# A change to a kernel

A Trainium2 kernel in raw Bass. Each change is traced through the code before it is run; then its result is given, and at the end why.

## The inputs

From the reference program:

~~~python
D_MODEL = 1024
BATCH = 1
SEQ = 256
DEPTH = 2
N_A_LAYERS = DEPTH // 2
N_B_LAYERS = DEPTH - N_A_LAYERS
PLE_DIM = 256
DN_ALPHA = (2.0 * DEPTH) ** 0.25
DN_BETA = (8.0 * DEPTH) ** -0.25
NORM_EPS = 1e-5
ML_HEADS = 8
ML_QK_DIM = D_MODEL // (2 * ML_HEADS)
ML_V_DIM = D_MODEL // ML_HEADS
ML_CHUNK = 64
ML_Q_END = ML_HEADS * ML_QK_DIM
ML_K_END = 2 * ML_HEADS * ML_QK_DIM
ML_V_END = ML_K_END + ML_HEADS * ML_V_DIM
ML_I_END = ML_V_END + ML_HEADS
ML_F_END = ML_I_END + ML_HEADS
ML_IN_COLS = ML_F_END + D_MODEL
MLA_HEADS = 8
MLA_NOPE_DIM = 128
MLA_ROPE_DIM = 64
MLA_V_DIM = 128
MLA_KV_RANK = 256
MLA_Q_RANK = 384
ROPE_THETA = 10000.0
ATTN_BLOCK = 128
PEER_HEADS = 8
PEER_N_KEYS = 128
PEER_N_EXPERTS = PEER_N_KEYS * PEER_N_KEYS
PEER_KEY_DIM = 256
PEER_HALF = PEER_KEY_DIM // 2
PEER_TOPK = 16
PEER_BLOCK = 128
DEPTH_2 = 1
HEAD_DIM = 64
NSA_HEADS = 8
NSA_KV_GROUPS = 2
NSA_REP = NSA_HEADS // NSA_KV_GROUPS
SB_HEADS = 8
CMP_BLOCK = 32
CMP_STRIDE = 16
def setup_inputs(seed=0):
    out = dict(first_inputs(seed))
    for name, value in second_inputs(seed + 1).items():
        if name != "x":
            out[name + "_2"] = value
    return out
def setup_inputs(seed=0):
    import zlib
    import numpy as np
    out = dict(_drawn_inputs(seed))
    spreads = {}
    factors = {'a_hn_g': 3.9,
     'kv_norm_g': 7.589,
     'b_q_norm_g': 8.0,
     'cmp_pos_k_2': 194.782,
     'cmp_pos_v_2': 24.387}
    for name, (base, spread) in spreads.items():
        noise = np.random.default_rng([zlib.crc32(name.encode()), seed]).standard_normal(out[name].shape)
        drawn = base * np.exp(spread * noise) if base else spread * noise
        out[name] = __import__('jax').numpy.asarray(drawn.astype(out[name].dtype))
    for name, factor in factors.items():
        out[name] = (out[name] * factor).astype(out[name].dtype)
    return out
~~~

## The kernel

This version passes the check below. Parts that the changes do not touch are left out, as marked.

~~~python
import math
from contextlib import ExitStack
import numpy as np
import concourse.bass as bass
from concourse import mybir
F32 = mybir.dt.float32
U32 = mybir.dt.uint32
I32 = mybir.dt.int32
ALU = mybir.AluOpType
ACT = mybir.ActivationFunctionType
AX = mybir.AxisListType.X
P = 128
D = 1024
T = 256
TB = T // P
# ... lines 16 to 37 left out
UNIT_BASE = tuple(sum(len(u) for u in UNIT_HEADS[:r]) for r in range(WINDOWS + 1))
UNITS = len(PAIRED)
CHOICES = UNIT_BASE[WINDOWS]
HD = 64
NCMP, CW = 15, 16
FF = 2816
FC = FF // P
SCALE = 1.0 / math.sqrt(HD)
SLOPES = [2.0 ** (-8.0 * (i + 1) / H) for i in range(H)]
FAR = 1e33
NEG = -1e30
ADA_COLS = (0, 1, 2, 3, 6, 7, 8, 9, 4, 5)
ADA_POOL = ADA_COLS[7:]
ADA_GATES = (10, 11)
SLOT = 4096
NW = 4
X_MIX, X_PEER, X_PLE = 1, 2, 3
X_LAYER = 3
X_HYBRID = DEPTH * X_LAYER + 1
SUM_SLOTS = ("sum", "move", "turn", "stats", "sqrt", "apply")
PLE_SLOTS = ("turn x", "move x", "gate 0a", "gate 0b", "gate 1a", "gate 1b", "product", "add")
MLA_SLOTS = ("turn x", "move x", "ckv", "cq a", "cq b", "kr", "rms", "rms sqrt", "rms scale", "turn c", "move c", "kn",
             "kvv", "q 0", "q 1", "move q", "rope")
NA = 4
ATT_SLOTS = NA + 7
OUT_SLOTS = ("out 0a", "out 0b", "out 1a", "out 1b", "add", "sqrt", "apply")
USTEPS = 5
CHOOSE_FROM = 5
PQ_SLOTS = CHOOSE_FROM + USTEPS * UNITS + 2
FIRST_UNITS = UNIT_BASE[2] - 1
FIRST_SLOTS = USTEPS * FIRST_UNITS + 6
RMS_SLOTS = ("rms", "rms sqrt", "rms apply")
NEXT_SLOTS = len(SUM_SLOTS) + len(PLE_SLOTS) + len(MLA_SLOTS) + ATT_SLOTS + len(OUT_SLOTS) + 2 + PQ_SLOTS
HYBRID = (dict(nsa=(9, 11, 13, 15), sb=(17, 22), ya=26, yb=30, n=33, pair=1),
          dict(nsa=tuple(range(9, 17)), sb=tuple(range(17, 21)), ya=26, yb=28, n=31, pair=2))
MIX_SLOTS = ("out 0a", "out 0b", "out 1a", "out 1b", "add", "sqrt", "apply", "turn", "move")
FGROUPS = tuple(tuple(range(c, min(c + 4, FC))) for c in range(0, FC, 4))
FFN_SLOTS = sum(2 * -(-len(g) // 2) for g in FGROUPS) + 2
DOWN_FIRST = 3
LAST_SLOTS = len(SUM_SLOTS) + len(PLE_SLOTS) + len(RMS_SLOTS) + HYBRID[0]["n"] + len(MIX_SLOTS) + FFN_SLOTS
NSA_HEADS = (((0, 1, 2, 3), (4, 5, 6, 7)), ((0, 2), (5, 7), (4, 6), (1, 3)))
# ... lines 79 to 85 stand in the diff
    done = 0
    for k in range(GROUPS):
        if k == 0:
            for _ in range(lead):
                next(slots)
                done += 1
        head(k)
        upto = min(n, lead + -(-(k + 1) * (n - lead) // over))
        while done < upto:
            next(slots)
            done += 1
        tail(k)
    assert done == n and next(slots, None) is None, (window, done, n)
def weave_parts(window, slots, head, tail):
    n, lead, over = PLAN[window]
    done = 0
    for k in range(GROUPS):
        if k == 0:
            for _ in range(lead):
                while next(slots) is None:
                    pass
                done += 1
        head(k)
        upto = min(n, lead + -(-(k + 1) * (n - lead) // over))
        first = True
        while done < upto:
            if next(slots) is not None:
                done += 1
            if first:
                tail(k)
                first = False
        if first:
            tail(k)
    assert done == n and next(slots, None) is None, (window, done, n)
def build(nc, a, out, dbg=None):
    with ExitStack() as ctx:
        program(nc, a, out, ctx, dbg or {})
def program(nc, a, out, ctx, dbg):
    def sb(name, shape, dt=F32):
        return ctx.enter_context(nc.sbuf_tensor(name, shape, dt))
    sems = {}
# ... lines 127 to 135 left out
    yt = sb("y_tok", [P, TB, D])
# ... lines 137 to 213 left out
    ada_part_in = [yt[:, i, :].rearrange("p (k n) -> p k n", k=2) for i in range(2)]
# ... lines 215 to 225 left out
    for tb in range(TB):
        c = carve(yt[:, 1 - tb, :])
# ... lines 228 to 246 left out
    N = dict(cb=c(TB, H, CW), cdist=c(TB, CW), dist=c(T), maskS=c(T), keep=c(T), vcm=c(H, HD), hid=c(2, CW),
             hidv=c(2, 4, CW), kc=c(2, CW), ga=c(24), w2=c(3, HD), m8=c(8), rv=c(2), cE=c(H, CW), cPT=c(P),
             cmx=c(H), csm=c(H), crc=c(H), mod=c(4, KC), bada=c(4, KC), ng=c(2, KC), gs=c(2, KC), posc=c(2, 16),
             kcv=c(4, T))
# ... lines 251 to 261 left out
    N.update(g1=zs[:, 0:D], g2=zs[:, D:2 * D])
    free_x = xT[:, :, P:T]
    b0.update(E=[free_x[:, 0:4, :], free_x[:, 4:8, :]], z=[zt[0]], t=[zt[1]], lk=[zt[2]], z1=[zt[3]])
    c = carve(yt[:, 1, :])
# ... lines 266 to 278 left out
    def _(pe):
# ... lines 280 to 311 left out
        def ada_load(j):
            i = nw[0]
            nw[0] += 1
            rec = dict(kind="w", src=rows(a["w_ada_2"][0], j * 512, 512), slot=i % NW, i=i, kc=KC, n=512, p=P, done=None)
            loads.append(rec)
            ada_order.append(j)
            ada_at[j] = (i % NW, 16 * (i // NW + 1), rec)
        def ada_sum(j):
            slot, _, rec = ada_at[j]
            pe.wait_ge(sem("ada_part"), ada_order.index(j) + 1)
            o = open_(f"ada{j}")
            close(mm(o[:, :], ones[:, :], ring[:, slot, (KC - 1) * 512:KC * 512]), f"ada{j}")
            last_use(rec, f"ada{j}")
        def aux(dst, src, key, after=None):
# ... lines 326 to 380 left out
        for nm, c0 in (("q", 0), ("k", H * QK)):
            w, rec = take(rows(win, c0, 512), KC, 512)
            for j in ADA_COLS[0:1] if nm == "q" else ADA_COLS[1:3]:
                ada_load(j)
            for ch in range(4):
                featT(f"{nm}{ch}", w, xT, slice(ch * P, (ch + 1) * P), KC)
                if nm == "k" and ch == 1:
                    ada_sum(ADA_COLS[0])
# ... lines 389 to 391 left out
        for tb in range(TB):
# ... lines 393 to 401 left out
        ada_sum(ADA_COLS[1])
        for half in range(2):
            w, rec = take(rows(win, A_V + half * 512, 512), KC, 512)
            for j in ADA_COLS[3:5] if half == 0 else ADA_COLS[5:6]:
                ada_load(j)
            for tb in range(TB):
                tok(f"v_{tb}_{half}", xT, w, cols(tb), 512, KC)
                if half == 0:
                    ada_sum(ADA_COLS[2 + tb])
            last_use(rec, f"v_1_{half}")
        ada_sum(ADA_COLS[4])
# ... lines 413 to 429 left out
        for tb in range(TB):
# ... lines 431 to 434 left out
        for h in range(H):
# ... lines 436 to 438 left out
            if h in (1, 2):
# ... lines 440 to 442 left out
                if half == 1:
                    ada_load(ADA_COLS[6])
            if h == 0:
                ada_sum(ADA_COLS[5])
# ... lines 447 to 450 left out
        for tb in range(TB):
            transposes("hT", hv, KC, tb, sem("h_ready"), tb + 1)
        for tb in range(TB):
# ... lines 454 to 456 left out
        def out0(tb, half, ks=range(KC)):
# ... lines 458 to 462 left out
        ada_sum(ADA_COLS[6])
# ... lines 464 to 526 left out
        def no_head(k):
            pass
        def sum_slots(l, tb):
# ... lines 530 to 540 left out
            for half in range(2):
                nm = f"pt{l}_{tb}_{half}"
                o = open_(nm)
                for k in range(4):
                    ins = nc.tensor.transpose(o[:, k * P:(k + 1) * P],
                                              yt[:, tb, half * 512 + k * P:half * 512 + (k + 1) * P], ident[:, :])
# ... lines 547 to 549 left out
            yield "sqrt"
# ... lines 551 to 570 left out
        def mla_slots(tb):
# ... lines 572 to 593 left out
            yield "rms sqrt"
            yield "rms scale"
            pe.wait_ge(sem("c_ready"), tb + 1)
            for nm, c0, n in ((f"ckvT_{tb}", 0, 2), (f"cqT_{tb}", KV_RANK, 3)):
                o = open_(nm)
                for k in range(n):
                    ins = nc.tensor.transpose(o[:, k * P:(k + 1) * P], yt[:, tb, c0 + k * P:c0 + (k + 1) * P],
# ... lines 601 to 685 left out
        def out_slots(tb):
# ... lines 687 to 697 left out
            yield "sqrt"
# ... lines 699 to 742 left out
                key_w["out"] = take(rows(a["w_out_2"][0], half * 512, 512), KC, 512)
            if half == 0 and part == 0:
                pe.wait_ge(sem("yT"), 2 * tb + 2)
            w, rec = key_w["out"]
            nm = f"mix2_{tb}_{half}"
            tok(nm, B[tb]["yT"], w, slice(0, P), 512, KC, ks=range(4 * part, 4 * part + 4))
            if part == 1:
                last_use(rec, nm)
        def gate_spread():
            for half in range(2):
                nm = f"g1_{half}"
                o = open_(nm)
                for c in range(4):
                    k = half * 4 + c
                    ins = mm(o[:, c * P:(c + 1) * P], adac[:, 4, k:k + 1].broadcast_to([P, P]), ident[:, :])
                close(ins, nm)
        def mix_slots():
            for half in range(2):
                for part in range(2):
                    out_piece(0, half, part)
                    if (half, part) == (0, 0):
                        b, k = place["bO_0"]
                        aux(N["g1"], a["bg1"], "hyb_gates", (bank_full[b], k + 1))
                        pe.wait_ge(sem("columns"), 1)
                        gate_spread()
                    yield f"out {half}{'ab'[part]}"
            yield "add"
            yield "sqrt"
            yield "apply"
            transposes("xT7", yt, KC, 0, xn_ready[0], 2)
            yield "turn"
            yield "move"
        def ffn_slots(tb):
            await_T("xT7", tb)
            for g, chs in enumerate(FGROUPS):
                n = len(chs) * P
                for nm, w_dram in ((f"fg{tb}_{g}", a["w_ffn_gate_2"][0]), (f"fu{tb}_{g}", a["w_ffn_up_2"][0])):
                    w, rec = take(rows(w_dram, chs[0] * P, n), KC, n)
                    o = open_(nm)
                    for e in range(len(chs)):
                        ins = feat(o, e * P, w, xT, slice(e * P, (e + 1) * P), range(KC), KC, cols(tb))
                        if e % 2 == 1:
# ... lines 785 to 790 stand in the diff
        down_n = [0]
        down_w = {}
        def down(tb, name, g, half, first, last):
            nm = f"{name}_{half}"
            chs = FGROUPS[g]
            if half == 0:
                pe.wait_ge(sem(f"hid{tb}"), g + 1)
                down_w[0] = take(a["w_ffn_down_2"][0][chs[0] * P:(chs[-1] + 1) * P, :].rearrange("(k p) n -> p k n", p=P),
                                 len(chs), D)
            w, rec = down_w[0]
            o = open_(nm) if g == first else bank(nm)
            held.add(place[nm][0])
            for k in range(len(chs)):
                ins = mm(o[:, :], B[tb]["hid"][:, chs[k], :], w[:, k, half * 512:half * 512 + 512],
                         g == first and k == 0, g == last and k == len(chs) - 1)
            if g == last:
                close(ins, nm)
                held.discard(place[nm][0])
                if half == 1:
                    last_use(rec, nm)
            elif half == 1:
                down_n[0] += 1
                ins.then_inc(sem("down_used"), 1)
                rec["done"] = (sem("down_used"), down_n[0])
        def down_first():
            for g in range(DOWN_FIRST):
                for half in range(2):
                    down(0, "dnA", g, half, 0, DOWN_FIRST - 1)
                    yield
        def hybrid_slots(tb):
            plan, X = HYBRID[tb], B[tb]
            w_in = a["w_in_2r"]
            n = (tb + 1) * P
            nsa_heads, sb_heads = NSA_HEADS[tb], SB_HEADS[tb]
            ng = len(nsa_heads)
            pend = {}
            touched = set()
            def rows_of(h):
                return slice((h % 2) * HD, (h % 2) * HD + HD)
            def key_rows(h):
                return slice(h // 4 * HD, h // 4 * HD + HD)
# ... lines 832 to 956 left out
                    open_(nm)
                w, rec = pend["mg"]
                for e in (2 * part, 2 * part + 1):
                    ins = feat(bank(nm), e * P, w, xT, slice(e * P, (e + 1) * P), range(KC), KC, cols(tb))
                if part == 1:
                    close(ins, nm)
                    last_use(rec, nm)
            def merge(nm, w_dram, src, half):
                if half == 0:
                    pend[nm] = take(rows(w_dram, 0, D), 4, D)
                w, rec = pend[nm]
                name = f"{nm}_{tb}_{half}"
                o = open_(name)
                for e in range(4):
                    ins = feat(o, e * P, w, src, slice((half * 4 + e) * P, (half * 4 + e + 1) * P), range(4), 4,
                               slice(0, P))
                close(ins, name)
                if half == 1:
                    last_use(rec, name)
            def compress():
                nm = f"cp_{tb}"
                o = open_(nm)
                ck = X["ckin"].rearrange("p v l g n -> p (v l g n)")
                for kv in range(2):
                    w, rec = take(a[f"cmp_w1_{'kv'[kv]}_2"][0].rearrange("(l p) m -> p l m", p=P), 16, P)
                    if kv == 0:
                        pe.wait_ge(sem("ckin_ready"), 2 * tb + 2)
                    for l in range(16):
                        q = l % 4
                        c0 = (kv * 16 + (l - 1 if q == 3 else l)) * 16
                        ins = mm(o[32 * q:32 * q + 32, kv * P:(kv + 1) * P], ck[:, c0:c0 + 32], w[:, l, :],
                                 kv == 0 and l < 4, kv == 1 and l >= 12)
                    if kv == 0:
                        ins.then_inc(sem("cmp_used"), 1)
                        rec["done"] = (sem("cmp_used"), tb + 1)
                close(ins, nm)
                last_use(rec, nm)
            def gather_compressed():
                moved(pe, f"cp_{tb}")
                for kv in range(2):
                    nm = f"ch{kv}_{tb}"
# ... lines 998 to 1007 stand in the diff
                for g, s in enumerate(plan["sb"]):
                    if i == s + 3:
                        bL(g)
                for gs in paired(plan["nsa"], 0, False):
                    nS(gs)
                for gs in paired(plan["sb"], 0, False):
                    bS(gs)
                if i == 19:
                    cO()
                for gs in paired(plan["nsa"], 6, True):
                    nO(gs)
                for gs in paired(plan["sb"], 6, True):
                    bO(gs)
                if i == 0:
                    transposes("xT6", yt, KC, tb, xn_ready[tb], 1)
                if i == 2:
                    await_T("xT6", tb)
                for nm, c0, s in (("cmp", 512, 2), ("nq", 0, 4), ("kk", 1024, 6), ("bq", 1816, 12), ("bk", 2328, 14)):
                    if i in (s, s + 1):
                        proj(nm, c0, i - s)
                if i == 7:
                    compress()
                if i == 9:
                    gather_compressed()
                if i == 10:
                    w, rec = take(rows(w_in, 1536, 280), KC, 280)
                    tok(f"vv_{tb}", xT, w, cols(tb), 280, KC)
                    last_use(rec, f"vv_{tb}")
                if i == 11:
                    moved(pe, f"ch0_{tb}")
                    moved(pe, f"ch1_{tb}")
                    nm = f"kc_{tb}"
                    o = open_(nm)
                    close(mm(o[:, 0:2 * CW], N["w2"][:, 0:2, :].rearrange("p a b -> p (a b)"),
                             N["hid"].rearrange("p g n -> p (g n)")), nm)
                    nm = f"vc_{tb}"
                    o = open_(nm)
                    close(mm(o[:, 0:HD], N["hidv"].rearrange("p g r n -> p (g r n)"), N["w2"][:, 2, :]), nm)
                if i == 13:
                    moved(pe, f"kc_{tb}")
                    for e in range(2):
                        open_(f"cS{e}_{tb}")
                    for x in range(4):
                        for e in range(2):
                            nm = f"cS{e}_{tb}"
                            r = slice(e * HD, e * HD + HD)
                            ins = mm(bank(nm)[:, x * CW:(x + 1) * CW], X["qT"][r, x, :], N["kc"][r, e, :])
                            if x == 3:
                                close(ins, nm)
                if i == 16:
                    pend["bv"] = take(rows(w_in, 2840, 512), KC, 512)
                if i in (16, 17):
                    w, rec = pend["bv"]
                    tok(f"bv_{tb}", xT, w, cols(tb), 512, KC, ks=range(4 * (i - 16), 4 * (i - 16) + 4))
                    if i == 17:
                        last_use(rec, f"bv_{tb}")
                        pe.wait_ge(sem("cprobs"), tb + 1)
                        nm = f"cT_{tb}"
                        o = open_(nm)
                        close(nc.tensor.transpose(o[:, 0:P], N["cE"].rearrange("p h n -> p (h n)"), ident[:, :]), nm)
                if 18 <= i < 26:
                    mg((i - 18) // 2, i % 2)
                for half in range(2):
                    if i == plan["ya"] + half:
                        moved(pe, f"nO_{tb}")
                        merge("ya", a["w_proj_a_2"][0], X["oaT"], half)
# ... lines 1074 to 1081 stand in the diff
            yield from ple_slots(1, 0)
            yield from RMS_SLOTS
            yield from hybrid_slots(0)
            yield from mix_slots()
            yield from ffn_slots(0)
        for r, slots in enumerate((first_slots(), next_slots(0), next_slots(1), last_slots())):
            start(r)
            weave(r, slots, no_head, row_tail(r))
        fill = down_first()
        for nm in sum_slots(1, 1):
            if nm == "sum":
                next(fill)
            if nm == "turn":
                for _ in range(3):
                    next(fill)
        for nm in ple_slots(1, 1):
            if nm == "gate 1b":
                next(fill)
        aux(lnp[:, 0, :], a["nfg"], "lnp", (x_ready[1], X_LAYER + X_PEER))
        for nm in hybrid_slots(1):
            if nm == "hybrid 0":
                next(fill)
                aux(N["g2"], a["bg2"], "hyb_gates")
        for half in range(2):
            for part in range(2):
                out_piece(1, half, part)
        for g in range(DOWN_FIRST, len(FGROUPS)):
            for half in range(2):
                down(0, "dnB", g, half, DOWN_FIRST, len(FGROUPS) - 1)
        transposes("xT7", yt, KC, 1, xn_ready[1], 2)
        for _ in ffn_slots(1):
            pass
        for g in range(len(FGROUPS)):
            for half in range(2):
                down(1, "dn", g, half, 0, len(FGROUPS) - 1)
    @block.sync
    def _(sp):
        sp.dma_start(xT[:, :, :], a["xTin"].rearrange("(k p) t -> p k t", p=P)).then_inc(sem("xT_loaded"), 16)
        done_of = {}
        for r in loads:
            if r["kind"] == "w":
# ... lines 1123 to 1132 left out
        for tb in range(TB):
            sp.wait_ge(sem("out_ready"), tb + 1)
            sp.dma_start(out[tb * P:(tb + 1) * P, :], yt[:, tb, :]).then_inc(sem("out_done"), 16)
        sp.wait_ge(sem("out_done"), 16 * TB)
    @block.gpsimd
    def _(pool):
        step = Steps(pool, "pool_step")
# ... lines 1140 to 1159 left out
        for (l, i), at in SPREAD_AT.items():
# ... lines 1161 to 1247 left out
    def _(act):
        step = Steps(act, "act_step")
# ... lines 1250 to 1259 left out
        def sqrt(n):
            nsq[0] += 1
            act.wait_ge(sem("var_ready"), nsq[0])
            f(sdv[:, 0:n], var[:, 0:n], ACT.Sqrt).then_inc(sem("sd_ready"), 1)
# ... lines 1264 to 1289 left out
        sqrt(16)
# ... lines 1291 to 1294 left out
        for tb in range(TB):
            evac_T("hT", A["hT"], tb)
        sqrt(1)
# ... lines 1298 to 1326 left out
        def sum_slots(l, tb):
            yield "sum"
            act.wait_ge(sem("chosen"), UNIT_BASE[min(l * TB + tb + 2, WINDOWS)])
            for half in range(2):
                evac(f"pe{l}_{tb}_{half}", yt[:, tb, half * 512:half * 512 + 512], whole)
# ... lines 1332 to 1334 left out
            sqrt(1)
            yield "sqrt"
            yield "apply"
        def ple_slots(l, tb):
            def gate(half):
                evac(f"pg{l}_{tb}_{half}", yt[:, tb, half * 512:half * 512 + 512], whole, fn=ACT.Tanh, scale=0.5)
# ... lines 1341 to 1351 left out
        def mla_slots(tb):
# ... lines 1353 to 1355 left out
            act.dma_start(yt[:, tb, 640:1024], a["qng"]).then_inc(sem("mla_par"), 16)
            yield "move x"
            yield "ckv"
            evac(f"ckv_{tb}", yt[:, tb, 0:KV_RANK], lambda ps: ps[:, 0:KV_RANK])
            yield "cq a"
            yield "cq b"
            evac(f"cq_{tb}", yt[:, tb, KV_RANK:640], lambda ps: ps[:, 0:Q_RANK])
# ... lines 1363 to 1367 left out
            sqrt(2)
            yield "rms sqrt"
# ... lines 1370 to 1403 left out
        def out_slots(tb):
# ... lines 1405 to 1409 left out
            sqrt(1)
            yield "sqrt"
# ... lines 1412 to 1429 left out
        def first_slots():
            for i in range(FIRST_SLOTS):
# ... lines 1432 to 1435 left out
                if i == 1:
                    sqrt(1)
# ... lines 1438 to 1461 left out
        def rms_slots():
            yield "rms"
            sqrt(1)
            yield "rms sqrt"
# ... lines 1466 to 1476 left out
        def hybrid_slots(tb):
# ... lines 1478 to 1506 left out
            for i in range(plan["n"]):
# ... lines 1508 to 1577 left out
                    if i == 20 + 2 * m:
                        evac(f"mg_{tb}_{m}", X["sg"][m], split(4), fn=ACT.Tanh, scale=0.5)
                if tb == 1 and i == 2:
                    for half in range(2):
                        evac(f"dnA_{half}", yt[:, 0, half * 512:half * 512 + 512], whole)
                yield f"hybrid {i}"
        def mix_slots():
            for nm in MIX_SLOTS[:5]:
                yield nm
            sqrt(1)
            yield "sqrt"
            yield "apply"
            yield "turn"
            act.wait_ge(sem("mod_ready"), 2)
            evac_norm("xT7", 1, 0)
            yield "move"
        def ffn_slots(tb):
            for g, chs in enumerate(FGROUPS):
                for x in range(2):
                    for e in range(-(-len(chs) // 2)):
                        if x == 1 and e == 0:
                            evac(f"fg{tb}_{g}", B[tb]["hid"][:, chs[0]:chs[-1] + 1, :], split(len(chs)), fn=ACT.Silu)
                        yield f"ffn {g} {x} {e}"
            yield "ffn last silu"
            yield "ffn last product"
        def last_slots():
            yield from sum_slots(1, 0)
            yield from ple_slots(1, 0)
            yield from rms_slots()
            yield from hybrid_slots(0)
            yield from mix_slots()
            yield from ffn_slots(0)
        for r, slots in enumerate((first_slots(), next_slots(0), next_slots(1), last_slots())):
            weave(r, slots, row_head(r), row_tail(r))
        for _ in sum_slots(1, 1):
            pass
        for _ in ple_slots(1, 1):
            pass
        for _ in rms_slots():
            pass
        for _ in hybrid_slots(1):
# ... lines 1619 to 1627 stand in the diff
        v = nc.vector
        step = Steps(dve, "dve_step")
        nsq = [0]
        nln = [0]
        def norm_loaded():
            if nln[0] == 0:
                dve.wait_ge(sem("lnp"), 16)
            else:
                for e in range(2):
                    for half in range(2):
                        moved(dve, f"ln{nln[0] - 1}_{e}_{half}")
            nln[0] += 1
        def inverse_sd(n):
            nsq[0] += 1
            dve.wait_ge(sem("sd_ready"), nsq[0])
            step(v.reciprocal(rstd[:, 0:n], sdv[:, 0:n]))
        def ln_stats(src):
            for half in range(2):
                step.go(v.bn_stats(bnst[:, half, :], src[half]))
            step.wait()
            step(v.bn_aggr(mv[:, :], bnst[:, :, :].rearrange("p a b -> p (a b)")))
            v.tensor_scalar(var[:, 0:1], mv[:, 1:2], LN_EPS, None, ALU.add).then_inc(sem("var_ready"), 1)
        def ln_apply(tb, src, frees=(), fresh=True, y=None):
            y = yt[:, tb, :] if y is None else y
            inverse_sd(1)
            for half in range(2):
                ins = v.tensor_scalar(y[:, half * 512:half * 512 + 512], src[half], mv[:, 0:1], rstd[:, 0:1],
                                      ALU.subtract, ALU.mult)
                if frees:
                    free(ins, frees[half])
                    moved(dve, frees[half])
                else:
                    step(ins)
            if fresh:
                norm_loaded()
            step(v.tensor_tensor(y, y, lnp[:, 0, :], ALU.mult))
            v.tensor_tensor(xt[:, tb, :], y, lnp[:, 1, :], ALU.add).then_inc(x_ready[tb], 1)
        def halves(tb, t=yt):
            return [t[:, tb, 0:512], t[:, tb, 512:1024]]
        def residual(name, tb, half, t=yt):
            nm = f"{name}_{tb}_{half}"
# ... lines 1669 to 1672 left out
        def ada_part(j):
            slot, loaded, _ = ada_at[j]
            dve.wait_ge(slot_loaded[slot], loaded)
            w = ring[:, slot, :].rearrange("p (k n) -> p k n", k=KC)
            step(v.tensor_scalar(w[:, 0, :], w[:, 0, :], scT[:, 0:1], None, ALU.mult))
            for k in range(1, KC):
                ins = v.scalar_tensor_tensor(w[:, k, :], w[:, k, :], scT[:, k:k + 1], w[:, k - 1, :], ALU.mult, ALU.add)
                if k < KC - 1:
                    step(ins)
            ins.then_inc(sem("ada_part"), 1)
        def ada_column(j):
            ps = full(dve, f"ada{j}")
            at = ADA_COLS.index(j)
            for e in range(4):
                ins = v.tensor_tensor_reduce(out=junk[:, :], in0=ps[:, e * P:(e + 1) * P], in1=ident[:, :], scale=1.0,
                                             scalar=0.0, op0=ALU.mult, op1=ALU.add,
                                             accum_out=adac[:, at // 2, (at % 2) * 4 + e:(at % 2) * 4 + e + 1])
                if e < 3:
                    step(ins)
            free(ins, f"ada{j}")
            moved(dve, f"ada{j}")
        def ada_gate(j):
            i = ADA_GATES.index(j)
            g = N["g2"][:, i * 512:(i + 1) * 512]
            dve.wait_ge(sem("hyb_gates"), 32)
            ps = full(dve, f"ada{j}")
            free(v.tensor_tensor(g, ps[:, :], g, ALU.add), f"ada{j}")
            moved(dve, f"ada{j}")
# ... lines 1701 to 1718 left out
        for j in ADA_COLS[0:3]:
            ada_part(j)
# ... lines 1721 to 1751 left out
        ada_column(ADA_COLS[0])
        m_arg(0)
        m_arg(1)
        ada_part(ADA_COLS[3])
        for j in ADA_COLS[1:3]:
            ada_column(j)
        for j in ADA_COLS[4:6]:
            ada_part(j)
        ada_column(ADA_COLS[3])
        for h in range(H):
# ... lines 1762 to 1771 left out
            if h == 1:
                ada_column(ADA_COLS[4])
            if h == 3:
                ada_column(ADA_COLS[5])
# ... lines 1776 to 1790 left out
        for tb in range(TB):
# ... lines 1792 to 1804 left out
        ada_part(ADA_COLS[6])
# ... lines 1806 to 1810 left out
        ada_column(ADA_COLS[6])
# ... lines 1812 to 1827 left out
        def choose(n):
# ... lines 1829 to 1832 left out
            C = {k: t[:, 0:UH] if k in ("tsv", "tp", "cand") else t for k, t in choice[tb].items()}
# ... lines 1834 to 1879 left out
        for _ in choose(0):
            pass
# ... lines 1882 to 1899 left out
        def sum_slots(l, tb):
# ... lines 1901 to 1907 left out
            yield "sqrt"
# ... lines 1909 to 1911 left out
        def ple_slots(l, tb):
            def product(half):
# ... lines 1914 to 1916 left out
                free(v.scalar_tensor_tensor(yt[:, tb, cs], yt[:, tb, cs], 1.0, ps[:, :], ALU.add, ALU.mult),
# ... lines 1918 to 1928 left out
            v.scalar_tensor_tensor(xt[:, tb, :], yt[:, tb, :], 0.5, xt[:, tb, :], ALU.mult, ALU.add
# ... lines 1930 to 1939 left out
        def mla_slots(tb):
            ckv, cq = yt[:, tb, 0:KV_RANK], yt[:, tb, KV_RANK:640]
# ... lines 1942 to 1956 left out
            yield "rms sqrt"
# ... lines 1958 to 1960 left out
            v.scalar_tensor_tensor(cq, cq, rstd[:, 1:2], yt[:, tb, 640:1024], ALU.mult, ALU.mult
# ... lines 1962 to 2001 left out
        def out_slots(tb):
# ... lines 2003 to 2010 left out
            yield "sqrt"
# ... lines 2012 to 2071 left out
        def next_slots(tb):
            for i, nm in enumerate(sum_slots(0, tb)):
                if tb == 0 and 0 < i <= len(ADA_POOL):
                    ada_column(ADA_POOL[i - 1])
# ... lines 2076 to 2083 left out
        def sum_squares(tb):
            step(v.tensor_tensor_reduce(out=yt[:, tb, :], in0=xt[:, tb, :], in1=xt[:, tb, :], scale=1.0,
# ... lines 2086 to 2088 left out
        def rms_slots(tb, n):
# ... lines 2090 to 2092 left out
            yield "rms sqrt"
            yield
            inverse_sd(1)
            v.tensor_scalar(yt[:, tb, :], xt[:, tb, :], rstd[:, 0:1], None, ALU.mult).then_inc(xn_ready[tb], 1)
# ... lines 2097 to 2102 left out
        def hybrid_slots(tb):
# ... lines 2104 to 2158 left out
            for i in range(plan["n"]):
# ... lines 2160 to 2192 left out
                                ins = v.tensor_tensor(X["ckin"][:, kv, hf * 8:hf * 8 + 8, g, 0:w],
                                                      base[:, :, n0 + hf:n0 + hf + w],
                                                      pc[:, hf * 8:hf * 8 + 8].unsqueeze(2).broadcast_to([P, 8, w]), ALU.add)
                                if (g, hf) != (1, 1):
                                    step.go(ins)
                        ins.then_inc(sem("ckin_ready"), 1)
                if i == 12:
                    nm = f"vc_{tb}"
                    ps = full(dve, nm)
                    free(v.tensor_tensor(N["vcm"], ps[:, 0:HD].unsqueeze(1).broadcast_to([P, H, HD]),
                                         N["m8"].unsqueeze(2).broadcast_to([P, H, HD]), ALU.mult), nm)
                if i == 14:
                    for e in range(2):
                        nm = f"cS{e}_{tb}"
                        ps = full(dve, nm)
                        free(v.scalar_tensor_tensor(N["cE"][:, 4 * e:4 * e + 4, :],
                                                    ps[:, 0:4 * CW].rearrange("p (i n) -> p i n", n=CW), SCALE,
                                                    N["cb"][:, tb, 4 * e:4 * e + 4, :], ALU.mult, ALU.add), nm)
                    moved(dve, f"cS0_{tb}")
                    moved(dve, f"cS1_{tb}")
                    step(v.tensor_reduce(N["cmx"], N["cE"], AX, ALU.max))
                    v.tensor_tensor(N["cE"], N["cE"], N["cmx"].unsqueeze(2).broadcast_to([P, H, CW]), ALU.subtract
                                    ).then_inc(sem("c_arg"), 1)
                if i == 16:
                    dve.wait_ge(sem("c_exp"), tb + 1)
                    step(v.tensor_reduce(N["csm"], N["cE"], AX, ALU.add))
                    step(v.reciprocal(N["crc"], N["csm"]))
                    step(v.scalar_tensor_tensor(N["crc"], N["crc"], N["rv"][:, tb:tb + 1],
                                                N["ga"].rearrange("p (h e) -> p h e", e=3)[:, :, 0], ALU.mult, ALU.mult))
                    v.tensor_tensor(N["cE"], N["cE"], N["crc"].unsqueeze(2).broadcast_to([P, H, CW]), ALU.mult
                                    ).then_inc(sem("cprobs"), 1)
                for half in range(2):
                    for x, at in enumerate((plan["ya"], plan["yb"])):
                        if i == at + 1 + half:
                            moved(dve, f"mg_{tb}_{2 * half + x}")
                            sg = X["sg"][2 * half + x]
                            nm = f"y{'ab'[x]}_{tb}_{half}"
                            ps = full(dve, nm)
                            free(v.scalar_tensor_tensor(sg, sg, 1.0, ps[:, :].rearrange("p (k t) -> p k t", k=4),
                                                        ALU.add, ALU.mult), nm)
                            moved(dve, nm)
# ... lines 2234 to 2248 stand in the diff
            nm = f"{name}_{tb}_{half}"
            ps = full(dve, nm)
            free(v.scalar_tensor_tensor(yt[:, tb, cs], ps[:, :], scale, g[:, cs], ALU.mult, ALU.mult), nm)
            moved(dve, nm)
        def gated_add(tb):
            v.tensor_tensor(xt[:, tb, :], xt[:, tb, :], yt[:, tb, :], ALU.add).then_inc(x_ready[tb], 1)
        def mix_slots():
            yield "out 0a"
            dve.wait_ge(sem("hyb_gates"), 16)
            for half in range(2):
                nm = f"g1_{half}"
                g = N["g1"][:, half * 512:half * 512 + 512]
                ps = full(dve, nm)
                free(v.tensor_tensor(g, ps[:, :], g, ALU.add), nm)
                moved(dve, nm)
            yield "out 0b"
            gated_half("mix2", 0, 0, N["g1"], 0.5)
            yield "out 1a"
            yield "out 1b"
            gated_half("mix2", 0, 1, N["g1"], 0.5)
            yield
            gated_add(0)
            dve.wait_ge(x_ready[0], X_HYBRID)
            sum_squares(0)
            yield "add"
            yield "sqrt"
            yield
            inverse_sd(1)
            v.tensor_scalar(yt[:, 0, :], xt[:, 0, :], rstd[:, 0:1], None, ALU.mult).then_inc(xn_ready[0], 1)
            yield "apply"
            yield "turn"
            yield "move"
        def ffn_slots(tb):
            def product(g):
                chs = FGROUPS[g]
                h = B[tb]["hid"][:, chs[0]:chs[-1] + 1, :]
                moved(dve, f"fg{tb}_{g}")
                nm = f"fu{tb}_{g}"
                ps = full(dve, nm)
                free(v.tensor_tensor(h, h, ps[:, 0:len(chs) * P].rearrange("p (c t) -> p c t", t=P), ALU.mult), nm)
                moved(dve, nm)
                dve.sem_inc(sem(f"hid{tb}"), 1)
            for g, chs in enumerate(FGROUPS):
                for x in range(2):
                    for e in range(-(-len(chs) // 2)):
                        if g and x == 0 and e == 0:
                            product(g - 1)
                        yield f"ffn {g} {x} {e}"
            yield "ffn last silu"
            product(len(FGROUPS) - 1)
            yield "ffn last product"
        def last_slots():
            yield from sum_slots(1, 0)
            yield from ple_slots(1, 0)
            yield from rms_slots(0, X_LAYER + X_PLE)
            yield from hybrid_slots(0)
            yield from mix_slots()
            yield from ffn_slots(0)
        for r, slots in enumerate((first_slots(), next_slots(0), next_slots(1), last_slots())):
            weave_parts(r, slots, row_head(r), row_tail(r))
        for _ in sum_slots(1, 1):
            pass
        for _ in ple_slots(1, 1):
            pass
        for _ in rms_slots(1, X_LAYER + X_PLE):
            pass
        for _ in hybrid_slots(1):
            pass
        for half in range(2):
            gated_half("mix2", 1, half, N["g1"], 0.5)
        gated_add(1)
        for _ in rms_slots(1, X_HYBRID):
            pass
        def final_norm(tb):
            dve.wait_ge(x_ready[tb], X_HYBRID + 1)
            sum_squares(tb)
            inverse_sd(1)
            dve.wait_ge(sem("lnp"), 16 * 2)
            v.scalar_tensor_tensor(yt[:, tb, :], xt[:, tb, :], rstd[:, 0:1], lnp[:, 0, :], ALU.mult, ALU.mult
                                   ).then_inc(sem("out_ready"), 1)
        for half in range(2):
            cs = slice(half * 512, half * 512 + 512)
            nm = f"dnB_{half}"
            moved(dve, f"dnA_{half}")
# ... lines 2333 to 2343 stand in the diff
            ps = full(dve, nm)
            free(v.tensor_tensor(yt[:, 1, cs], ps[:, :], N["g2"][:, cs], ALU.mult), nm)
            moved(dve, nm)
        gated_add(1)
        final_norm(1)
def layouts(inputs):
    g = {k: np.asarray(v) for k, v in inputs.items()}
    bc = lambda v: np.ascontiguousarray(np.broadcast_to(v, (P,) + v.shape))
    cols = lambda v: np.ascontiguousarray(v.reshape(-1, P).T)
    d = {k: g[k] for k in ("a_w_in", "a_w_out", "kv_w_up", "b_w_dq", "b_w_out", "peer_w_q",
                           "ple_w_gate", "w_ada_2", "cmp_w1_k_2", "cmp_w1_v_2", "w_proj_a_2", "w_proj_b_2", "w_out_2", "w_ffn_gate_2", "w_ffn_up_2",
                           "w_ffn_down_2")}
    w = g["kv_w_down"]
    r1, r2 = w[:, KV_RANK:KV_RANK + RHALF], w[:, KV_RANK + RHALF:]
    d["kv_w_down_r"] = np.concatenate([w[:, :KV_RANK]] + [r1] * 4 + [r2] * 4, axis=1)
    w = g["b_w_uq"][0].reshape(Q_RANK, 2, 4, 192)
    d["b_w_uq_p"] = np.concatenate([w[..., :128].reshape(Q_RANK, 2, 512), w[..., 128:160].reshape(Q_RANK, 2, 128),
                                    w[..., 160:].reshape(Q_RANK, 2, 128)], axis=2).reshape(Q_RANK, 1536)
    w = g["w_in_2"][0]
    twice = lambda c0: [w[:, c0 + j * HD:c0 + (j + 1) * HD] for j in (0, 0, 1, 1)]
    d["w_in_2r"] = np.concatenate([w[:, :512]] + twice(512) + twice(640) + twice(768) + twice(1024)
                                   + [w[:, 896:1024], w[:, 1152:]], axis=1)
    d["cmp_w2"] = np.ascontiguousarray(np.stack([g["cmp_w2_k_2"][0]] * 2 + [g["cmp_w2_v_2"][0]], axis=1))
    d["x"] = g["x"][0]
    d["xTin"] = np.ascontiguousarray(g["x"][0].T)
    d["pT_wp"] = np.concatenate([g["p"][:, 0].transpose(0, 2, 1), g["ple_w_proj"]], axis=2)
    d["pos"] = bc(g["positions"][0])
    d["invf"] = np.tile((np.float32(THETA) ** (-np.arange(0, ROPE, 2, dtype=np.float32) / np.float32(ROPE))), 4)[:, None].astype(np.float32)
    gb = np.stack([g["ln_g"], g["ln_b"]], axis=2)
    d["lnp"] = np.ascontiguousarray(np.broadcast_to(gb[:, :, None], (DEPTH, 2, P, 2, D)))
    d["hng"] = bc(g["a_hn_g"][0])
    d["bif"] = np.ascontiguousarray(g["a_b_if"][0].T)
    d["kvg"] = bc(g["kv_norm_g"])
    d["qng"] = bc(g["b_q_norm_g"][0])
    d["keysT"] = np.ascontiguousarray(g["peer_sub_keys"].transpose(0, 4, 1, 2, 3).reshape(DEPTH, P, 2048))
    d["uv"] = np.concatenate([g["peer_u"], g["peer_v"]], axis=2).reshape(DEPTH * NEXP, 2 * D)
    d["cT"] = cols(g["c_2"][0])
    b = g["b_ada_2"][0].reshape(6, D)
    d["badaT"] = np.ascontiguousarray(np.stack([cols(b[i]) for i in (0, 1, 3, 4)], axis=1))
    d["bg1"], d["bg2"] = bc(b[2]), bc(b[5])
    d["ngT"] = np.ascontiguousarray(np.stack([cols(g["norm_mix_g_2"][0]), cols(g["norm_ffn_g_2"][0])], axis=1))
# ... lines 2385 to 2388 left out
def kernel(**inputs):
# ... lines 2390 to 2393 left out
    aps = {k: nc.dram_tensor("in_" + k, v.shape, mybir.dt.from_np(v.dtype), kind="ExternalInput").ap()
           for k, v in d.items()}
    out = nc.dram_tensor("out", (T, D), F32, kind="ExternalOutput").ap()
    build(nc, aps, out)
    r = run(nc, [{"in_" + k: v for k, v in d.items()}], core_ids=[0])
    return r.results[0]["out"].reshape(1, T, D)
~~~

## The check

Each version is built for the chip and then run in the instruction-level simulator with its race detector on. The run must end, and the outputs must be finite and agree with the reference within bounds. A version can fail by a data race, a semaphore race, a deadlock, NaN or inf, wrong values, a read of memory that it has not written, or a refusal by the build. The simulator fills memory that was never written with NaN and refuses most reads of bytes that still belong to an earlier tile.

## Change 1, to the kernel above

~~~diff
--- before.py
+++ after.py
@@ -79,7 +79,7 @@
 SB_HEADS = (((0, 2, 4, 6), (1, 3, 5, 7)), ((0, 2), (1, 3), (4, 6), (5, 7)))
 NSA_BEFORE = (0, 2 * len(NSA_HEADS[0]))
 SB_BEFORE = (0, len(SB_HEADS[0]))
-ADA_AT = {5: 10, 9: 11}
+ADA_AT = {0: 10, 1: 11}
 PLAN = ((FIRST_SLOTS, 5, GROUPS - 4), (NEXT_SLOTS, 0, GROUPS - 2), (NEXT_SLOTS, 0, GROUPS - 2), (LAST_SLOTS, 0, GROUPS - 2))
 def weave(window, slots, head, tail):
     n, lead, over = PLAN[window]
@@ -785,6 +785,10 @@
                             if e == len(chs) - 1:
                                 close(ins, nm)
                                 last_use(rec, nm)
+                                if tb == 1 and nm[1] == "g" and g in ADA_AT:
+                                    ada_load(ADA_AT[g])
+                                if tb == 1 and nm[1] == "g" and g - 2 in ADA_AT:
+                                    ada_sum(ADA_AT[g - 2])
                             yield f"ffn {nm} {e}"
             yield "ffn last silu"
             yield "ffn last product"
@@ -998,10 +1002,6 @@
                     o = open_(nm)
                     close(mm(o[:, 0:16], maskQ[:, kv * P:(kv + 1) * P], gatherT[:, :]), nm)
             for i in range(plan["n"]):
-                if tb == 1:
-                    for s, j in ADA_AT.items():
-                        if i == s + 3:
-                            ada_sum(j)
                 for g, s in enumerate(plan["nsa"]):
                     if i == s + 4:
                         nT(g)
@@ -1074,8 +1074,6 @@
                     if i == plan["yb"] + half:
                         moved(pe, f"bO_{tb}")
                         merge("yb", a["w_proj_b_2"][0], X["obT"], half)
-                if tb == 1 and i in ADA_AT:
-                    ada_load(ADA_AT[i])
                 yield f"hybrid {i}"
         def last_slots():
             yield from sum_slots(1, 0)
@@ -1619,9 +1617,9 @@
             pass
         sqrt(1)
         evac_norm("xT7", 1, 1)
-        sqrt(1)
-        for _ in ffn_slots(1):
-            pass
+        for nm in ffn_slots(1):
+            if nm == "ffn 5 0 0":
+                sqrt(1)
         sqrt(1)
     @block.vector
     def _(dve):
@@ -2234,15 +2232,6 @@
                             if x == 1:
                                 v.tensor_tensor(X["yT"][:, 4 * half:4 * half + 4, :], sg, X["sg"][2 * half], ALU.add
                                                 ).then_inc(sem("yT"), 1)
-                if tb == 1:
-                    for s, j in ADA_AT.items():
-                        if i == s + 2:
-                            ada_part(j)
-                        if i == s + 4:
-                            if j in ADA_GATES:
-                                ada_gate(j)
-                            else:
-                                ada_column(j)
                 yield f"hybrid {i}"
         def gated_half(name, tb, half, g, scale):
             cs = slice(half * 512, half * 512 + 512)
@@ -2333,11 +2322,16 @@
             ps = full(dve, nm)
             free(v.tensor_tensor(yt[:, 0, cs], ps[:, :], yt[:, 0, cs], ALU.add), nm)
             moved(dve, nm)
-        step(v.tensor_tensor(yt[:, 0, :], yt[:, 0, :], N["g2"], ALU.mult))
-        gated_add(0)
-        final_norm(0)
-        for _ in ffn_slots(1):
-            pass
+        for nm in ffn_slots(1):
+            for g, j in ADA_AT.items():
+                if nm == f"ffn {g + 1} 0 1":
+                    ada_part(j)
+                if nm == f"ffn {g + 3} 0 0":
+                    ada_gate(j)
+            if nm == "ffn 5 0 0":
+                step(v.tensor_tensor(yt[:, 0, :], yt[:, 0, :], N["g2"], ALU.mult))
+                gated_add(0)
+                final_norm(0)
         for half in range(2):
             cs = slice(half * 512, half * 512 + 512)
             nm = f"dn_{half}"
~~~

### Trace

1. The hunks in order.
- `ADA_AT` goes from `{5: 10, 9: 11}` (hybrid slot to adaLN column block) to `{0: 10, 1: 11}` (FFN group to block).
- PE `ffn_slots`: for tb = 1, after the closing matmul of `fg1_g`, `ada_load(ADA_AT[g])` for g = 0, 1 and `ada_sum(ADA_AT[g - 2])` for g = 2, 3. These touch the weight ring (`NW = 4` slots), `loads`, semaphore `ada_part` and PSUM banks named `ada10`, `ada11`.
- PE `hybrid_slots`: the `ada_sum` block at `s + 3` and the `ada_load` block at `i in ADA_AT` go.
- ACT: the `sqrt(1)` before `ffn_slots(1)` moves into its loop, at `ffn 5 0 0`.
- DVE `hybrid_slots`: `ada_part` at `s + 2` and `ada_gate` at `s + 4` go.
- DVE tail: `ffn_slots(1)` now runs `ada_part(j)` at `ffn {g+1} 0 1`, `ada_gate(j)` at `ffn {g+3} 0 0`, and the `g2` product, `gated_add(0)` and `final_norm(0)` at `ffn 5 0 0`.

2. Do the new names trigger? `nm` is `fg1_0`, so `nm[1]` is `g`; for the up projection it is `u`. FC = 22, so FGROUPS has six groups, five of 4 chunks and one of 2. Loads therefore come after `fg1_0` and `fg1_1`, and sums after `fg1_2` and `fg1_3`. Each fires once. Blocks 10 and 11 are both in `ADA_GATES`, so `ada_gate` is the right consumer.

3. Does the `ada_part` count still match? `ada_sum` waits `ada_order.index(j) + 1`. Blocks 10 and 11 were loaded last, in this order, and still are. DVE runs `ada_part(10)` at `ffn 1 0 1` and `ada_part(11)` at `ffn 2 0 1`, the same order. The count closes.

4. ACT against DVE over `sqrt`. `sqrt(1)` waits `var_ready` at its own count, and `inverse_sd` waits `sd_ready`. DVE reaches `final_norm(0)` after `product(4)` and the yield of `ffn 5 0 0`; ACT reaches its `sqrt` at the same yield, after the Silu of `fg1_4`. Neither sits before something the other still needs: `product(4)` needs Silu 4, which ACT has already issued. The order of `sqrt` calls is unchanged: `xn` norm, tb 0 final, tb 1 final. Closed.

5. Is `N["g2"]` complete before it is multiplied? `ada_gate(10)` writes columns 0 to 511 at `ffn 3 0 0` and `ada_gate(11)` writes 512 to 1023 at `ffn 4 0 0`. Both wait `hyb_gates` at 32 and end in `moved(dve, ...)`. The product with `yt[:, 0, :]` comes at `ffn 5 0 0`, and the dnB adds into `yt[:, 0, :]` end in `moved` too. The operands are SBUF, plus one PSUM input each in `ada_gate` and in the dnB adds, which is legal for VectorE. Closed.

6. How many ring slots lie between a load and the sum that retires it? `ada_load` does `i = nw[0]`, `nw[0] += 1`, `slot=i % NW`, and the loaded count is `16 * (i // NW + 1)`. That count is right only if every load in the ring, weights taken by `take` included, draws from the one counter and takes its slot in turn. The body of `take` is left out, but its results feed `last_use(rec, ...)` in the same way, and SP walks the single list `loads`.

Let the take of `fg1_0` be index n. PE's program order then gives:
- n: `fg1_0`, slot s
- n+1: `ada10`, slot s+1
- n+2: `fu1_0`, slot s+2
- n+3: `fg1_1`, slot s+3
- n+4: `ada11`, slot s
- n+5: `fu1_1`, slot s+1
- n+6: `fg1_2`, slot s+2
- then `ada_sum(10)`.

7. Who releases slot s+1? The record of `ada10` starts with `done=None`, and the only thing that sets it is `last_use(rec, f"ada{j}")` in `ada_sum`, the end of a matmul reading `ring[:, slot, (KC - 1) * 512:KC * 512]`. For block 10 PE issues that matmul after the last matmul of `fg1_2`. The load of `fu1_1` overwrites slot s+1, so it has to wait for that matmul. The SP lines with this wait are left out (1123 to 1132), but `done_of` there and the `done` field of each record exist for it; without it, every weight load would overwrite a live slot.

8. Can PE get to `ada_sum(10)` without `fu1_1`? PE runs `fg1_1`, then `fu1_1`, then `fg1_2`. The matmuls of `fu1_1` read ring slot s+1 after its load. The Trainium skill's TensorE page keeps matmuls in program order and lets only weight loads move ahead, and a PE wait for semaphores stands in the same stream. So PE waits for the `fu1_1` load, SP waits for `ada10`'s matmul, and that matmul stands behind PE's wait.

9. Can anything else break this cycle? DVE's `ada_part(10)` needs only the `ada10` load, and its completion raises `ada_part`, but it does not set `done`. Prefetching by SP does not help either, since slots are fixed by index. The cycle is in the order of the streams and so holds on every schedule.

10. Was the old placement inside the limit? Old `ada10`: loaded at the end of hybrid slot 5, summed at the start of slot 8. The takes between are `kk` at 6 and two in `compress()` at 7, three in all; with the ada load that fills exactly four slots. Old `ada11`: loaded at the end of 9, summed at the start of 12, with only `vv` between. Both stay within three. The new first one has five loads between (n+2 to n+6), and the fourth, `fu1_1`, lands on the unreleased slot. So the difference is real and is not a property of the old code.

11. The second block, briefly: `ada11` at n+4 would be retired after `fg1_3` at n+8, and that slot is reused by n+8 itself, `fg1_3` (`fu1_2` is n+7). It would hang there too, but it is never reached.

12. Weighing. Values, counts and DVE ordering close. The ring cycle at `fu1_1` is certain: PE, SP and then ACT, which waits for `fg1_2`, and DVE, which waits for `fu1_1`, all stop. The only printed gap is the exact SP wait; were it absent, the fault would be a race, which is much less likely. Forecast: a deadlock in the second token block's FFN, group 1.

Verdict before the run: it deadlocks (chance of passing: 3 in 100).

### Result

The version deadlocked.

~~~text
DeadlockException: Deadlock detected!
simulate(): machine quiescent with 15 timeline(s) still parked — deadlock:
  Core 0: PE waits for SP, SP waits for PE.
  Core 0: PE is stuck at I-8343 (EventSemaphore, just before kernel.py:298): slot_loaded3 (Sem119) is 464 and must be >= 480. SP I-8924 (DMACopy, kern
~~~

## Trying a fix

Steps 6 to 8 found it: PE's `slot_loaded3` at 464, needing 480, is the thirtieth load of ring slot 3, evidently `fu1_1`; SP's line is cut. Each sum must precede the fourth later load, so `g - 1`, which also cures `ada11` (step 11).

~~~diff
--- before.py
+++ after.py
@@ -788,6 +788,6 @@
                                 if tb == 1 and nm[1] == "g" and g in ADA_AT:
                                     ada_load(ADA_AT[g])
-                                if tb == 1 and nm[1] == "g" and g - 2 in ADA_AT:
-                                    ada_sum(ADA_AT[g - 2])
+                                if tb == 1 and nm[1] == "g" and g - 1 in ADA_AT:
+                                    ada_sum(ADA_AT[g - 1])
                             yield f"ffn {nm} {e}"
             yield "ffn last silu"
~~~

`ada_sum(10)` now precedes `fu1_1` (n+5), and `ada_sum(11)` follows `fg1_2` (n+6), before n+8. DVE's `ada_part(10)` needs only `product(0)`, and `ada_part(11)` only `product(1)`, so no new cycle forms. Each PSUM result waits longer: four banks are opened after `ada10`, through `fu1_2`, before its gate, which should fit eight. The left-out homes of `scT` and `ones` are the remaining risk, since both are now read later. A pass is likely. Chance of passing: 84 in 100.

The patched version passed the check.

The run confirms that the moved sums end the deadlock in the simulator; the patched version was not run on a chip. It cures the cycle for `ada10`; the `ada11` half was not tested alone. Less PE work now stands between each load and its sum. "needs only `product(0)`" is false, since `ada_part` also waits for `slot_loaded`. "evidently `fu1_1`" rests on loads left out. By the same count, moving only the loads one group later, with the sums left where change 1 had them, would also serve; this was not run.

## Why change 1 failed

With `slot=i % NW` and `NW = 4`, at most three loads may follow an ada load before PE issues the matmul that releases its slot, unless PE waits neither for the fourth nor for any load behind it in `loads`, directly or through another engine, before that matmul. In the old placement hybrid slots 5 to 8 and 9 to 12 kept within this. A chip would hang too: the waits are the program's own, and the Trainium skill's hang page lists unsatisfiable semaphore waits as a cause.

The trace in hindsight. The cause was right, and steps 6 to 8 decided it. Step 7 overreaches in "every weight load would overwrite a live slot": the first four loads enter empty slots. Steps 6 and 7 rested on the left-out body of `take` and SP's left-out wait; the message's PE and SP cycle bears out that wait. Step 12 is wrong to call the SP wait the only gap, since the bodies of `take`, `proj` and other helpers such as `nS`, on which steps 6 and 10 count loads, are left out too. Step 11's second cycle, `ada11` at n+4 against `fg1_3` at n+8, recounts correctly but was not reached. Step 9's "needs only the `ada10` load" is also too strong, since `product(0)` stands before `ada_part(10)` on DVE; the cycle does not turn on it.

To carry over. When a load into a fixed-order ring or its releasing use is moved in the program, count the loads between them: here the release must be issued on PE before PE waits, directly or through another engine, for the load NW places later or for any load behind it.
